# A change to a kernel

A Trainium2 kernel in Tile. Each change is traced through the code before it is run; then its result is given, and at the end why.

## The inputs

From the reference program:

~~~python
D_MODEL = 1024
BATCH = 1
SEQ = 512
DEPTH = 2
DEC_BATCH = 1
DEC_SEQ = 256
PAST_LEN = 128
HEAD_DIM = 64
N_ATT_HEADS = 8
D_ATT = N_ATT_HEADS * HEAD_DIM
D_CONV = D_MODEL - D_ATT
D_IN = 3 * D_ATT + 2 * D_CONV
CONV_KERNEL = 31
FFN_CONV_KERNEL = 3
D_FF = 2816
DILATED_PATTERNS = ((128, 1), (512, 4), (2048, 16))
N_BUCKETS = 32
REL_MAX_DIST = 1024
EPS = 1e-6
NEG = -1e30
ATT_SCALE = 1.0 / math.sqrt(HEAD_DIM)
kernel_name = "hybrid_dilated_conformer_encoder"
_drawn_inputs = setup_inputs
def setup_inputs(seed: int = 0) -> dict:
    key = jax.random.key(seed)
    ks = jax.random.split(key, 20)
    f32 = jnp.float32
    nrm = lambda k, shape, s: jax.random.normal(k, shape, f32) * s
    return {
        "x_prompt": nrm(ks[0], (BATCH, SEQ, D_MODEL), 1.0),
        "x_sample": nrm(ks[1], (DEC_BATCH, DEC_SEQ, D_MODEL), 1.0),
        "c_prompt": nrm(ks[2], (BATCH, D_MODEL), 1.0),
        "c_sample": nrm(ks[3], (DEC_BATCH, D_MODEL), 1.0),
        "rel_bias": nrm(ks[4], (N_BUCKETS, N_ATT_HEADS), 0.5),
        "norm1_g": 1.0 + nrm(ks[5], (DEPTH, D_MODEL), 0.05),
        "norm2_g": 1.0 + nrm(ks[6], (DEPTH, D_MODEL), 0.05),
        "w_ada": nrm(ks[7], (DEPTH, D_MODEL, 6 * D_MODEL), 0.5 * D_MODEL ** -0.5),
        "b_ada": nrm(ks[8], (DEPTH, 6 * D_MODEL), 0.02),
        "w_in": nrm(ks[9], (DEPTH, D_MODEL, D_IN), D_MODEL ** -0.5),
        "q_norm_g": 1.0 + nrm(ks[10], (DEPTH, HEAD_DIM), 0.05),
        "k_norm_g": 1.0 + nrm(ks[11], (DEPTH, HEAD_DIM), 0.05),
        "conv_dw_w": nrm(ks[12], (DEPTH, CONV_KERNEL, D_CONV), CONV_KERNEL ** -0.5),
        "conv_dw_b": nrm(ks[13], (DEPTH, D_CONV), 0.02),
        "conv_ln_g": 1.0 + nrm(ks[14], (DEPTH, D_CONV), 0.05),
        "conv_ln_b": nrm(ks[15], (DEPTH, D_CONV), 0.02),
        "w_out": nrm(ks[16], (DEPTH, D_MODEL, D_MODEL), D_MODEL ** -0.5),
        "w_up": nrm(ks[17], (DEPTH, D_MODEL, 2 * D_FF), D_MODEL ** -0.5),
        "ffn_dw_w": nrm(ks[18], (DEPTH, FFN_CONV_KERNEL, D_FF), FFN_CONV_KERNEL ** -0.5),
        "w_down": nrm(ks[19], (DEPTH, D_FF, D_MODEL), D_FF ** -0.5),
    }
def setup_inputs(seed=0):
    import zlib
    import numpy as np
    out = dict(_drawn_inputs(seed))
    spreads = {}
    factors = {'rel_bias': 3.025,
     'norm1_g': 4.844,
     'q_norm_g': 8.0,
     'k_norm_g': 8.0,
     'conv_dw_b': 8.0,
     'conv_ln_g': 4.951,
     'conv_ln_b': 8.0}
    for name, (base, spread) in spreads.items():
        noise = np.random.default_rng([zlib.crc32(name.encode()), seed]).standard_normal(out[name].shape)
        drawn = base * np.exp(spread * noise) if base else spread * noise
        out[name] = __import__('jax').numpy.asarray(drawn.astype(out[name].dtype))
    for name, factor in factors.items():
        out[name] = (out[name] * factor).astype(out[name].dtype)
    return out
~~~

## The kernel

This version passes the check below. Parts that the changes do not touch are left out, as marked.

~~~python
import heapq
import math
from contextlib import ExitStack
import numpy as np
import concourse.bass as bass
import concourse.tile as tile
from concourse import mybir
from concourse._compat import with_exitstack
from concourse.masks import make_identity
F32 = mybir.dt.float32
F32R = mybir.dt.float32r
AF = mybir.ActivationFunctionType
ALU = mybir.AluOpType
PSUM = bass.MemoryType.PSUM
P = 128
D = 1024
NT = 768
S0, S1 = 512, 256
GROUPS = ((0, S0), (S0, S1))
L = 2
KD = D // P
HD = 64
NH = 8
DFF = 2816
NF = DFF // P
TAPS = 31
PAD = TAPS // 2
OFF1 = S0 + PAD
UPW = NT + 3 * PAD
ACW = NT + PAD
EPS = 1e-6
BIG = 1e30
CHUNKS = (4, 4, 4, 4, 2, 4)
RAW = 5
ACT = 28
HALF = NT // 2
SEVEN = (6, 1)
SUMS_FROM = (NF, 1)
SUMS_RATE = (0.0, 1.1)
AR = 2
PAIRS = 4
ADA_MIX = (2, 20)
ADA_FFN = (2, 56)
RATES = (0.7, 0.7, 0.5, 0.8)
GAPS = (0.9, 0.9, 0.6)
AT_DELAY = (0.5, 2.5, 2.2, 2.0)
LN_DELAY = (1.6, 2.0, 1.6, 1.0)
QK_DELAY = (3.0, 2.5)
TILE_GAP = (0.8, 0.5)
SUM_DELAY = (1.0, 8.0)
SQ_DELAY = (0.0, 1.0)
LIVE = 5
NORM_ACT = True
class Times:
    def __init__(self):
        self.free = {}
        self.ready = {}
    def of(self, *aps):
        return max([self.ready.get(a.tensor.name, 0.0) for a in aps] or [0.0])
def _width(a):
    return math.prod(list(a.shape)[1:])
class Engine:
    def __init__(self, times, engine, name):
        self.t, self.e, self.name = times, engine, name
        times.free[name] = 0.0
    def cost(self, op, out, ins, kw):
        n = max(_width(out), max([_width(a) for a in ins] or [0]) if op == "tensor_reduce" else 0)
        space = any(a.space == PSUM for a in ins)
        if self.name == "DVE":
            pointer = sum(_width(a) == 1 for a in ins) > 0 and op in ("scalar_tensor_tensor",)
            rate = 0.55 if op in ("tensor_scalar", "tensor_copy", "tensor_scalar_mul") and not space and n >= 64 else 1.042
            return (n * rate + 150 + 65 * pointer + 85 * ("accum_out" in kw)) / 1e3
        if self.name == "ACT":
            fixed = 160 if space else 200
            return (n * 0.833 + fixed + 80 * (not isinstance(kw.get("scale", 1.0), float)) + 190 * ("accum_out" in kw)) / 1e3
        if self.name == "POOL":
            return 2.4 if kw.get("op") == ALU.pow else (n * 2.15 + 200) / 1e3
        return 0.0
    def __getattr__(self, op):
        f = getattr(self.e, op)
        def call(*args, par=1, **kw):
            named = [kw[k] for k in ("out", "accum_out") if isinstance(kw.get(k), bass.AP)]
            ins = [a for k, a in kw.items() if isinstance(a, bass.AP) and k not in ("out", "accum_out")]
            plain = [a for a in args if isinstance(a, bass.AP)]
            outs = named if "out" in kw else plain[:1] + named
            ins += plain if "out" in kw else plain[1:]
            r = f(*args, **kw)
            t = self.t
            start = max(t.free[self.name], t.free["PE"] if self.name != "PE" else 0.0, t.of(*ins))
            if self.name == "PE":
                if op == "transpose":
                    d, late = 0.109, 0.2
                else:
                    m = args[2] if len(args) > 2 else kw["rhs"]
                    n = _width(m)
                    d = (n * 0.4336 + 7 if m.dtype == F32R else max(n * 1.7, 200)) / 1e3 / par
                    late = 0.2
                t.free["PE"] = start + d
                end = start + d + late
            else:
                end = t.free[self.name] = start + self.cost(op, outs[0], ins, kw)
                end += 0.06
            for o in outs:
# ... lines 104 to 107 left out
def encoder(ctx: ExitStack, tc: tile.TileContext, xT, cT, rel_bias, onehot, nlog, wada, wadaT, wada_g2, bada,
# ... lines 109 to 112 left out
    V, S, G = (Engine(times, e, n) for e, n in ((nc.vector, "DVE"), (nc.scalar, "ACT"), (nc.gpsimd, "POOL")))
    pool = lambda name, bufs, **k: ctx.enter_context(tc.tile_pool(name=name, bufs=bufs, **k))
# ... lines 115 to 118 left out
    att = pool("att", 4)
# ... lines 120 to 122 left out
    def at(name):
        return act.tile([P, NT], F32R, tag="act", name=name)
    def af(name):
        return act.tile([P, NT], F32, tag="act", name=name)
    def wide(name, w, kind=F32):
        return act.tile([P, w], kind, tag="wide", name=name, bufs=5)
    def bank(name):
        return psum.tile([P, 512], F32, tag="ps", name=name)
    busy = [0]
    def tmp(name, held=True):
        busy[0] += held
        return att.tile([P, 512], F32, tag="sp", name=name, bufs=6)
    def st(name, n):
        return small.tile([P, n], F32, tag=f"s{n}", name=name)
    clock = [0.0]
    times.free["PE"] = 0.0
    seq = [0]
    due = []
    done = set()
    demand = {}
    side = {"gen": None, "gap": 1.0, "acc": 0.0}
    conv_bg = {"gen": None, "rate": 0.0, "acc": 0.0}
    def after(dt, fn):
        seq[0] += 1
        heapq.heappush(due, (clock[0] + dt, seq[0], fn))
    def task(fn, *aps):
        state = []
        def run():
            if not state:
                state.append(1)
                fn()
        after(max(times.of(*aps) - clock[0], 0.0), run)
        return run
    def run_due():
        while due and due[0][0] <= clock[0]:
            heapq.heappop(due)[2]()
    def conv_step(force=False):
        if conv_bg["gen"] is not None and (force or conv_bg["acc"] >= 0.86):
            conv_bg["acc"] -= 0.86
            if next(conv_bg["gen"], 0) == 0:
                conv_bg["gen"] = None
    def side_step():
        if side["gen"] is not None and next(side["gen"], 0) == 0:
            side["gen"] = None
    def tick(dt, main=True):
        clock[0] += dt
        times.free["PE"] = clock[0]
        run_due()
        if main:
            feed()
        if conv_bg["gen"] is not None:
            conv_bg["acc"] = min(conv_bg["acc"] + dt * conv_bg["rate"], 2.0)
            conv_step()
        if main and side["gen"] is not None:
            side["acc"] = min(side["acc"] + dt, 1.5 * side["gap"])
            if side["acc"] >= side["gap"]:
                side["acc"] -= side["gap"]
                side_step()
    def wait(*keys):
        for key in keys:
            while key not in done:
                if key in demand:
                    demand.pop(key)()
                elif due:
                    t, _, fn = heapq.heappop(due)
                    clock[0] = max(clock[0], t)
                    fn()
                elif side["gen"] is not None:
                    side_step()
                elif conv_bg["gen"] is not None:
                    conv_step(True)
                else:
                    raise RuntimeError(f"nothing left to emit for {key}")
    ident = const.tile([P, P], F32, name="ident")
    make_identity(nc, ident)
    ones = const.tile([P, 1], F32, name="ones")
    V.memset(ones, 1.0)
    mhalf = const.tile([P, 16], F32, name="mhalf")
    V.memset(mhalf, -0.5)
    sel = const.tile([P, 2], F32, name="sel")
# ... lines 203 to 206 left out
    def load_const(name, src):
        t = const.tile(list(src.shape), F32, name=name)
        nc.sync.dma_start(t, src)
        return t
    c_sb = load_const("c_sb", cT)
    sc = const.tile([P, KD, 32], F32, name="sc")
# ... lines 213 to 217 left out
    x = [const.tile([P, NT], F32, name=f"x{j}") for j in range(KD)]
    for j in range(KD):
        nc.sync.dma_start(x[j], xT[:, j, :])
    stream = []
    def ada_items(l, kind, js):
        return [("a", l, kind, j, q) for j in js for q in range(2)]
    def layer_items(l):
        mix = [w_in[l, u] for u in range(20)]
        mix += [w_out[l, u] for u in range(8)]
        ff, u0, f = [], 0, 0
        pend, later = 0, []
        for n, nk in enumerate(CHUNKS):
            hold = nk if n == len(CHUNKS) - 1 else 1
            for i in range(nk):
                ups = [w_up[l, 2 * f], w_up[l, 2 * f + 1]]
                if n < SEVEN[l]:
                    ff += [("w", a) for a in ups]
                else:
                    ff += [("A", ups[0]), ("G", ups[1]), ("S", None)] + later + [("B", None), ("R", None)]
                    later = []
                f += 1
                if i == hold - 1:
                    later = [("w", w_down[l, u0 + q]) for q in range(pend)]
                    u0 += pend
                if n < SEVEN[l] or n == len(CHUNKS) - 1 and i == nk - 1:
                    ff += later
                    later = []
            pend = nk
        ff += [("w", w_down[l, u0 + q]) for q in range(pend)]
        return [("w", a) for a in mix], ff
    def spread(items, extra, first, last):
        out, n = [], 0
        for i, it in enumerate(items):
            out.append(it)
            while n < len(extra) and i >= first + n * (last - first) / len(extra):
                out.append(extra[n])
                n += 1
        return out
# ... lines 256 to 265 left out
    def source(it):
        if it[0] == "a":
            return wada[it[3] + KD * (it[2] == 2), it[4]]
        if it[0] == "d":
            return wada_g2[it[2] - 40] if it[1] == 0 else wadaT[it[1] - 1, it[2]]
        return it[1]
    loaded = []
    state = {"item": 0, "live": 0, "n": 0, "fed": 0.0, "hold": True, "raws": 0}
    ready = []
    held = {}
    def load_ahead(most=RAW):
        while len(loaded) < len(stream):
            it = stream[len(loaded)]
            sums = any(a[0] in "AGSBR" for a in stream[state["item"]:len(loaded) + 1])
            if it[0] in "SBR":
                loaded.append(None)
                continue
            if state["raws"] >= min(most, RAW - sums):
                return
            r = wraw.tile([P, 8 * P], F32, tag="raw", name=f"raw{len(loaded)}")
            nc.sync.dma_start(r, source(it))
            loaded.append(r)
            state["raws"] += 1
    mod = [const.tile([P, 48, 2], F32, name=f"mod{l}") for l in range(L)]
    A = [const.tile([P, 2, KD, 2], F32, name=f"A{l}") for l in range(L)]
    opened = {}
    def ada_rows(ps, w, k0):
        for k in range(w.shape[1]):
            c = 32 * ((k0 + k) % 4)
            nc.tensor.matmul(ps[c:c + 32, :256], sc[:, k0 + k, :], w[:, k, :],
                             start=(k0 + k < 4), stop=(k0 + k >= 4), tile_position=(0, c))
        clock[0] += 0.13 * w.shape[1]
    def ada_columns(l, kind, j, ps):
        r = small.tile([P, 256], F32, tag="ar", name=f"ar{l}{kind}{j}", bufs=AR)
        S.activation(r, ps[:, :256], AF.Copy)
        def second():
            p2 = bank(f"adb{l}{kind}{j}")
            cols = (8 + j, j) if kind == 0 else (32 + j, 24 + j) if kind == 1 else (16 + 2 * j, 17 + 2 * j)
            for i, c in enumerate(cols):
                nc.tensor.matmul(p2[:, 2 * i:2 * i + 2], r[:, i * P:(i + 1) * P], sel, start=True, stop=True)
            for i, c in enumerate(cols):
                V.tensor_scalar_add(mod[l][:, c, :], p2[:, 2 * i:2 * i + 2], bada_sb[:, l, c:c + 1])
            if kind < 2:
                V.tensor_scalar(A[l][:, kind, j, :], mod[l][:, cols[0], :], 1.0, ng_sb[:, l, kind, j:j + 1],
                                        op0=ALU.add, op1=ALU.mult)
            clock[0] += 0.4
            done.add(("mod", l, kind, j))
        after(0.8, second)
    def ada(l, kind, j, q, r):
        if q == 0:
            opened[l, kind, j] = bank(f"ada{l}{kind}{j}")
        ps = opened[l, kind, j]
        ada_rows(ps, r.rearrange("p (k n) -> p k n", k=4), 4 * q)
        if q == 1:
            ada_columns(l, kind, j, ps)
    rows = {}
    def condition_rows():
        for g in range(2):
            t = rows[g] = att.tile([P, 1024], F32, tag="PT", name=f"cr{g}", bufs=3)
            for b in range(2):
                p = bank(f"cr{g}{b}")
                for k in range(4):
                    nc.tensor.transpose(p[:, k * P:(k + 1) * P], sc[:, 4 * b + k, g:g + 1].to_broadcast([P, P]), ident)
                S.activation(t[:, 512 * b:512 * b + 512], p, AF.Copy)
        rows["out"] = att.tile([P, 1024], F32, tag="PT", name="cro", bufs=3)
    def ada_dots(l, t, r):
        if not rows:
            condition_rows()
        for g in range(2):
# ... lines 335 to 347 left out
    def consume():
# ... lines 349 to 362 left out
        else:
# ... lines 364 to 366 left out
            if it[0] == "B":
                state["live"] -= 1
                held["b"] = True
                hi, lo = (whl.tile([P, 4 * P], F32R, tag=f"{c}b", name=f"w{c}{n}", bufs=1) for c in "hl")
            else:
                hi = whl.tile([P, 8 * P], F32R, tag="hi", name=f"wh{n}")
                lo = whl.tile([P, 8 * P], F32R, tag="lo", name=f"wl{n}")
# ... lines 374 to 381 left out
    def whole(n, r, hi, lo, freed=1):
# ... lines 383 to 385 left out
        else:
            def low():
                if n in open_low:
                    open_low.remove(n)
                    S.activation(lo, r, AF.Copy, scale=-1.0)
                    nc.gpsimd.dma_start(out=lo, in_=r, accum_op=ALU.add)
                    state["raws"] -= freed
                    load_ahead()
# ... lines 394 to 396 left out
    def in_turn(n, steps):
        left = list(steps)
        def go():
            if left:
                left.pop(0)[0]()
                if left:
                    after(max(times.of(*left[0][1]) - clock[0], 0.0), go)
        def force():
            while left:
                left.pop(0)[0]()
        low_of[n] = force
        go()
    def split(hi, lo, r):
        return [(lambda: S.activation(hi, r, AF.Copy), (r,)), (lambda: V.tensor_tensor(lo, r, hi.bitcast(F32), op=ALU.subtract), (hi,))]
    def first_block(n, r, hi, lo):
        held["a"] = r
        in_turn(n, split(hi, lo, r))
    def sums(n, r, hi, lo):
        a, g = held["a"], held["g"]
        s = held["s"] = wraw.tile([P, 8 * P], F32, tag="raw", name=f"sum{n}")
        state["raws"] += 1
        def add():
            V.tensor_tensor(s[:, :512], g[:, :512], g[:, 512:], op=ALU.add)
            V.tensor_tensor(s[:, 512:], s[:, :512], a[:, :512], op=ALU.subtract)
        held["sums"] = n
        in_turn(n, [(add, ())] + split(hi, lo, s))
    def last_block(n, r, hi, lo):
        held["last"] = n
        in_turn(n, split(hi[:, :512], lo[:, :512], held["g"][:, 512:]))
# ... lines 426 to 430 left out
        def add():
            V.tensor_tensor(g[:, :512], a[:, :512], g[:, :512], op=ALU.subtract)
            V.tensor_tensor(g[:, 512:], a[:, 512:], s[:, 512:], op=ALU.subtract)
        def freed():
            V.tensor_tensor(lo, g, hi.bitcast(F32), op=ALU.subtract)
            state["raws"] -= 3
            load_ahead()
        in_turn(n, [(add, ())] + split(hi, lo, g)[:1] + [(freed, (hi,))])
    def feed():
        if not state["hold"] and state["item"] < len(stream) and clock[0] - state["fed"] >= (1.3 if stream[state["item"]][0] in "wad" else 0.6):
            kind = stream[state["item"]][0]
            if kind in "adG" or kind == "B" and not held.get("b") or kind != "B" and state["live"] < PAIRS and len(ready) < (2 if kind == "w" and stream[state["item"] - 1][0] in "wad" else 4):
                consume()
    def unit():
        while not ready:
            consume()
        u = ready.pop(0)
        if u[2] in low_of:
            low_of.pop(u[2])()
        return u[:2]
    def release(n=1):
        state["live"] -= n
    def kslices(u):
        return [(u[0][:, k * P:(k + 1) * P], u[1][:, k * P:(k + 1) * P]) for k in range(8)]
    def three(ps, wh, wl, xh, xl, first, last):
        nc.tensor.matmul(ps, wl, xh, start=first, stop=False)
        nc.tensor.matmul(ps, wh, xl, start=False, stop=False)
        nc.tensor.matmul(ps, wh, xh, start=False, stop=last)
    def span(g):
        o, w = GROUPS[g]
        return slice(o, o + w)
# ... lines 462 to 474 left out
    def rowcast(r, n, name):
        p = bank(name)
        for i in range(n):
            nc.tensor.transpose(p[:, i * P:(i + 1) * P], r[:, i:i + 1].to_broadcast([P, P]), ident)
        return p
    def rstd(p, n, scale, name):
        v = st(name + "v", 16)
        V.tensor_scalar(v[:, :n], p, scale, EPS, op0=ALU.mult, op1=ALU.add)
        r = st(name + "r", 16)
        G.tensor_tensor(r[:, :n], v[:, :n], mhalf[:, :n], op=ALU.pow)
        return r
# ... lines 486 to 489 left out
        held = {}
        def add(j):
            sq = tmp(f"sq{tag}{j}", False)
            S.activation(sq[:, :w], x[j][:, span(g)], AF.Square)
            after(SQ_DELAY[1], lambda: gather(j, sq))
        def gather(j, sq):
            if j > 0:
                V.tensor_tensor(sq[:, :w], held["sq"][:, :w], sq[:, :w], op=ALU.add)
            held["sq"] = sq
            if j == KD - 1:
                after(SUM_DELAY[g], sums)
        def sums():
            p = bank(f"ns{tag}")
            for i in range(n):
                nc.tensor.matmul(p[:, i:i + 1], held["sq"][:, i * P:(i + 1) * P], ones, start=True, stop=True)
            clock[0] += 0.2 * n
            r = rstd(p[:, :n], n, 1.0 / D, f"n{tag}")
            after(0.9, lambda: cast(r))
        def cast(r):
            rb = rowcast(r, n, f"nb{tag}")
            clock[0] += 0.11 * n
            for j in range(KD):
                after(0.3 + TILE_GAP[g] * j, lambda j=j: tile_of(j, rb))
        def tile_of(j, rb):
            if hs[j] is None:
                hs[j] = (at(f"h{l}{h}_{j}h"), at(f"h{l}{h}_{j}l"))
            wait(("mod", l, h, j))
            modulate(l, h, j, (g,), hs[j], (rb[:, :w],), G)
# ... lines 518 to 532 left out
    def accumulate(l, gate, ot, g, ps):
        V.scalar_tensor_tensor(x[ot][:, span(g)], ps, mod[l][:, gate + ot, g:g + 1], x[ot][:, span(g)],
                                       op0=ALU.mult, op1=ALU.add)
    def part(l, gate, xs, name):
        nk = len(xs)
        for q in range(nk):
            u = kslices(unit())
            for i in range(8 // nk):
                ot = q * (8 // nk) + i
                (ps,) = product([u[i * nk:(i + 1) * nk]], xs, f"{name}_{ot}")
                for g in range(2):
                    accumulate(l, gate, ot, g, ps[g])
            release()
    def last_part(l, gate, xs, name, nxt, need=None):
        us = []
        for g, (o, w) in enumerate(GROUPS):
            if need:
                wait((need, g))
            add = nxt and square_sums(*nxt[:2], g, nxt[2])
            for ot in range(KD):
                if g == 0 and ot % 2 == 0:
                    us.append(kslices(unit()))
                ps = bank(f"{name}_{ot}{g}")[:, :w]
                for k in range(4):
                    three(ps, *us[ot // 2][4 * (ot % 2) + k], xs[k - 4][0][:, span(g)], xs[k - 4][1][:, span(g)], k == 0, k == 3)
                    tick(3 * (w / 2400 + 0.003))
                accumulate(l, gate, ot, g, ps)
                if nxt:
                    after(SQ_DELAY[0], lambda add=add, ot=ot: add(ot))
                else:
                    nc.sync.dma_start(yT[:, ot, span(g)], x[ot][:, span(g)])
                if g == 1 and ot % 2:
                    release()
    def setup():
        c = {}
        c["qkg"] = qkg_sb
        c["cw"] = load_const("cw_sb", conv_w)
        c["cv"] = load_const("cv_sb", conv_v)
        c["fw"] = load_const("fw_sb", ffn_w)
        qs = const.tile([P, L], F32, name="qs_sb")
        V.tensor_scalar_mul(qs, c["qkg"][:, :, 0], -1.0 / math.sqrt(HD))
        c["qs"] = qs
        return c
    bt = dram.tile([NH, 1024], F32, name="bt")
    def bias_by_distance():
        rb_sb = const.tile([32, NH], F32, name="rb_sb")
# ... lines 579 to 584 left out
            def half(b=b, oh=oh, nl=nl):
                p = bank(f"bt{b}")
                nc.tensor.matmul(p[:NH, :], rb_sb, oh[:32, :512], start=True, stop=True)
                V.scalar_tensor_tensor(nl[:NH, :512], p[:NH, :], -1.0, nl[:NH, :512], op0=ALU.mult, op1=ALU.add)
                nc.sync.dma_start(bt[:, b * 512:(b + 1) * 512], nl[:NH, :512])
            after(12.0 + b, half)
    tables = []
    def bias_table(l, h):
        t = att.tile([P, 896], F32, tag="G", name=f"G{l}_{h}", bufs=3)
        a = bt[h:h + 1, :]
        nc.sync.dma_start(t, bass.AP(tensor=a.tensor, offset=a.offset, ap=[[1, P], [1, 896]]))
        tables.append(t)
    def backward(a):
        (ps, pn), (fs, fn) = a.ap
        return bass.AP(tensor=a.tensor, offset=a.offset + fs * (fn - 1), ap=[[ps, pn], [-fs, fn]])
    def mixer(l, K, hs, nxt):
# ... lines 601 to 607 left out
        def gate_tile(i, pv, pg):
            up[i] = wide(f"up{l}_{i}", UPW)
            nc.gpsimd.memset(up[i][:, 0:PAD], 0.0)
            nc.gpsimd.memset(up[i][:, PAD + S0:OFF1 + PAD], 0.0)
            nc.gpsimd.memset(up[i][:, UPW - PAD:UPW], 0.0)
            for g, (o, w) in enumerate(GROUPS):
                sg = tmp(f"sg{l}{i}{g}", False)
                S.activation(sg[:, :w], pg[g], AF.Sigmoid)
                o2 = PAD + (OFF1 if g else 0)
                V.tensor_tensor(up[i][:, o2:o2 + w], pv[g], sg[:, :w], op=ALU.mult)
            done.add(("up", i))
# ... lines 619 to 632 left out
        def mean(i):
            p = bank(f"lm{l}{i}")
            for c in range(6):
                o = c * P if c < 4 else OFF1 + (c - 4) * P
                nc.tensor.matmul(p[:, c:c + 1], acc[i][:, o:o + P], ones, start=True, stop=True)
            clock[0] += 1.1
            if i == 0:
                V.tensor_scalar_mul(mu[:, :6], p[:, :6], 1.0 / 512)
            else:
                V.scalar_tensor_tensor(mu[:, :6], p[:, :6], 1.0 / 512, mu[:, :6], op0=ALU.mult, op1=ALU.add)
            if i == 3:
                after(0.4, lambda: centre(0))
# ... lines 645 to 651 left out
            def one(i):
                if i < 4:
                    z = acc[i][:, o2:o2 + w]
                    V.tensor_tensor(z, z, mb[:, :w], op=ALU.subtract)
                    sq.append(tmp(f"ls{l}{g}{i}", False))
                    S.activation(sq[i][:, :w], z, AF.Square)
                if i > 1:
                    V.tensor_tensor(sq[i - 1][:, :w], sq[i - 2][:, :w], sq[i - 1][:, :w], op=ALU.add)
                if i < 4:
                    after(LN_DELAY[0] * n / 4, lambda: one(i + 1))
                else:
                    after(LN_DELAY[1], lambda: variance(g, sq[3]))
            one(0)
        def variance(g, sq):
            o, w = GROUPS[g]
            n = w // P
            p2 = bank(f"lv{l}{g}")
            for a in range(n):
                nc.tensor.matmul(p2[:, a:a + 1], sq[:, a * P:(a + 1) * P], ones, start=True, stop=True)
            r = rstd(p2[:, :n], n, 1.0 / 512, f"lr{l}{g}")
            clock[0] += 0.2 * n
            if g == 0:
                after(0.5, lambda: centre(1))
            after(LN_DELAY[2], lambda: scale_shift(g, r))
# ... lines 676 to 713 left out
        def values(hh):
            for hp in (2 * hh, 2 * hh + 1):
                vt[hp] = af(f"v{l}_{hp}")
            def evacuate(pr, ps):
                for i in range(2):
                    S.activation(vt[2 * hh + i][:, pr * 256:(pr + 1) * 256].rearrange("p (a n) -> p a n", a=2),
                                         ps.rearrange("p (a n) -> p a n", a=2)[:, :, i * P:(i + 1) * P], AF.Copy)
            tokens(hh, "v", evacuate)
            done.add(("v", hh))
# ... lines 723 to 732 left out
                def moments():
                    ss = st(f"hs{tag}", 16)
                    V.tensor_reduce(out=ss[:, :8], in_=heads(sq), op=ALU.add, axis=mybir.AxisListType.X)
                    busy[0] -= 1
                    r = rstd(ss[:, :8], 8, 1.0 / HD, f"hr{tag}")
                    after(QK_DELAY[0], lambda: scale(r))
                def scale(r):
                    qn = tmp(f"hn{tag}")
                    V.tensor_tensor(heads(qn), heads(ps), r[:, :8].unsqueeze(2).to_broadcast([P, 8, HD]), op=ALU.mult)
                    after(QK_DELAY[1], lambda: turn(qn))
# ... lines 743 to 757 left out
        def attention():
# ... lines 759 to 768 left out
            def start(n):
# ... lines 770 to 779 left out
                den = small.tile([P, 1], F32, tag="den", name=f"den{tag}")
                def soft():
                    sp = hold["sp"] = tmp(f"sp{tag}")
                    B = tables[base + 2 * hp + s]
                    c0 = 384 - P * i
                    V.tensor_tensor_reduce(out=sp[:, :w], in0=ps[:, :w], in1=backward(B[:, 896 - c0 - w:896 - c0]),
                                                   op0=ALU.add, op1=ALU.min, scale=1.0, scalar=3e38, accum_out=nm)
                    S.activation(sp[:, :w], sp[:, :w], AF.Exp, scale=-1.0, bias=nm, accum_out=den)
                    if last[2 * hp + s] == n and 2 * hp + s + 3 < NH:
                        bias_table(l, 2 * hp + s + 3)
                    after(AT_DELAY[1], normal)
                def normal():
                    sp = hold["sp"]
                    V.reciprocal(den, den)
                    if NORM_ACT:
                        S.activation(sp[:, :w], sp[:, :w], AF.Copy, scale=den)
                    else:
                        V.tensor_scalar_mul(sp[:, :w], sp[:, :w], den)
                    after(AT_DELAY[2], turn)
                def turn():
                    sp = hold["sp"]
                    busy[0] -= 1
                    if qi == 0:
                        pts[hp, g, qh, s] = att.tile([P, 4, 256], F32, tag="PT", name=f"PT{tag}", bufs=3)
                    PT = pts[hp, g, qh, s]
# ... lines 805 to 839 left out
        conv_bg["gen"] = conv_taps()
# ... lines 841 to 869 left out
        for i in range(2 - l, 4):
# ... lines 871 to 874 left out
            gate_tile(i, pv, pg)
        conv_bg["rate"] = RATES[1]
        values(0)
        qk(0, 0)
        qk(0, 1)
        side["gen"] = attention()
        conv_bg["rate"] = RATES[2]
        side["gap"] = GAPS[0]
        qk(1, 0)
# ... lines 884 to 889 left out
        wait(("att", 2), ("att", 3))
        conv_bg["rate"] = RATES[3]
        part(l, 16, cat[2:4], f"pb{l}")
        wait(("conv", 0))
        last_part(l, 16, cat, f"pc{l}", nxt, "conv")
    def ffn(l, K, hs, nxt):
        key = ("h", l, 1)
        def hidden(f, ua, ug):
            gc = af(f"gc{l}_{f}")
            hi, lo = at(f"hh{l}_{f}"), at(f"hl{l}_{f}")
            for g, (o, w) in enumerate(GROUPS):
                z = gc[:, o:o + w]
                w0, w1, w2 = (K["fw"][:, l, f, t:t + 1] for t in range(3))
                S.activation(z, ug[g], AF.Copy, scale=w1)
                V.scalar_tensor_tensor(z[:, 1:], ug[g][:, :w - 1], w0, z[:, 1:], op0=ALU.mult, op1=ALU.add)
                V.scalar_tensor_tensor(z[:, :w - 1], ug[g][:, 1:], w2, z[:, :w - 1], op0=ALU.mult, op1=ALU.add)
                S.activation(z, z, AF.Gelu_apprx_tanh)
                V.tensor_tensor(z, ua[g], z, op=ALU.mult)
            S.activation(hi, gc, AF.Copy)
            G.tensor_tensor(lo, gc, hi.bitcast(F32), op=ALU.subtract)
            return hi, lo
        blocks = {}
        def column(k, c):
            sl = slice(c * HALF, (c + 1) * HALF)
            return hs[k][0][:, sl], hs[k][1][:, sl]
        def token_sums():
            def home(i):
                if i < 5:
                    return wide(f"ts{l}_{i}", NT, F32R)
                if i < 8:
                    return att.tile([P, NT], F32R, tag="G", name=f"ts{l}_{i}", bufs=3)
                if i < 11:
                    return att.tile([P, NT], F32R, tag="PT", name=f"ts{l}_{i}", bufs=3)
                return None
            def keep(i, k, t):
                b = home(4 * i + k)
                if b is None:
                    hi, lo = (att.tile([P, 512], F32R, tag="sp", name=f"ts{l}_{c}", bufs=6)[:, :HALF] for c in "hl")
                else:
                    hi, lo = b[:, :HALF], b[:, HALF:]
                blocks[i, k] = (hi, lo)
                S.activation(hi, t, AF.Copy)
                V.tensor_tensor(lo, t, hi.bitcast(F32), op=ALU.subtract)
            def minus(p, q, name):
                t, u = (tmp(f"{c}{name}", False)[:, :HALF] for c in "tu")
                V.tensor_tensor(t, p[0].bitcast(F32), q[0].bitcast(F32), op=ALU.subtract)
                yield 1
                V.tensor_tensor(u, p[1].bitcast(F32), q[1].bitcast(F32), op=ALU.subtract)
                yield 1
                V.tensor_tensor(t, t, u, op=ALU.add)
                yield 1
                return t
            for k in range(4):
                t = yield from minus(column(k, 1), column(k, 0), f"s1{l}{k}")
                keep(0, k, t)
                yield 1
                p = column(k + 4, 1)
                u = tmp(f"s2{l}{k}", False)[:, :HALF]
                V.tensor_tensor(u, p[0].bitcast(F32), t, op=ALU.subtract)
                yield 1
                V.tensor_tensor(u, u, p[1].bitcast(F32), op=ALU.add)
                yield 1
                keep(1, k, u)
                yield 1
            while any(it[0] == "d" for it in stream[state["item"]:]):
                yield 1
            for k in range(4):
                t = yield from minus(column(k + 4, 1), column(k, 1), f"s3{l}{k}")
                keep(2, k, t)
                yield 1
        def last_sums():
            for k in range(4):
                t, u = (tmp(f"{c}4{l}{k}", False)[:, :HALF] for c in "tu")
                p, q, to = column(k + 4, 0), blocks[1, k], column(k, 1)
                V.tensor_tensor(t, p[0].bitcast(F32), q[0].bitcast(F32), op=ALU.subtract)
                V.tensor_tensor(u, p[1].bitcast(F32), q[1].bitcast(F32), op=ALU.subtract)
                V.tensor_tensor(t, t, u, op=ALU.add)
                S.activation(to[0], t, AF.Copy)
                V.tensor_tensor(to[1], t, to[0].bitcast(F32), op=ALU.subtract)
        def seven(f):
            tag = f"{l}_{f}"
            def add(ps, u, half, xs, first):
                for k in range(4):
                    b = slice((4 * half + k) * P, (4 * half + k + 1) * P)
                    for m, (p, q) in enumerate(((1, 0), (0, 1), (0, 0))):
                        nc.tensor.matmul(ps, u[p][:, b], xs[k][q], start=first and k == 0 and m == 0, stop=k == 3 and m == 2,
                                         skip_group_check=True)
                    tick(3 * (HALF / 2400 + 0.003))
            b11, b21, b22 = ([column(k + 4 * i, c) for k in range(4)] for i, c in ((0, 0), (1, 0), (1, 1)))
            t1, t2, t3 = ([blocks[i, k] for k in range(4)] for i in range(3))
            t4 = [column(k, 1) for k in range(4)]
            left, right = slice(0, HALF), slice(HALF, NT)
            w0, w1, w2 = (K["fw"][:, l, f, t:t + 1] for t in range(3))
            zs = []
            o = {}
            def into(to, bank_, plus):
                if plus is None:
                    S.activation(to, bank_, AF.Copy)
                else:
                    V.tensor_tensor(to, bank_, plus, op=ALU.add)
            def scaled(g):
                c, w = GROUPS[g]
                z = tmp(f"gz{tag}{g}", False)[:, :w]
                o["gz", g] = z
                S.activation(z, o["gv"][:, c:c + w], AF.Copy, scale=w1)
                chain(f"t{g}", lambda: taps(g), z)
            def taps(g):
                c, w = GROUPS[g]
                z, gv = o["gz", g], o["gv"]
                V.scalar_tensor_tensor(z[:, 1:], gv[:, c:c + w - 1], w0, z[:, 1:], op0=ALU.mult, op1=ALU.add)
                V.scalar_tensor_tensor(z[:, :w - 1], gv[:, c + 1:c + w], w2, z[:, :w - 1], op0=ALU.mult, op1=ALU.add)
                chain(f"e{g}", lambda: gelu(g), z)
            def gelu(g):
                S.activation(o["gz", g], o["gz", g], AF.Gelu_apprx_tanh)
            tail = []
            def chain(name, fn, *aps):
                tail.append(task(fn, *aps))
            def settle():
                while tail:
                    tail.pop(0)()
            def times_gelu():
                settle()
                for g, (c, w) in enumerate(GROUPS):
                    V.tensor_tensor(o["av"][:, c:c + w], o["av"][:, c:c + w], o["gz", g], op=ALU.mult)
            def ends():
                hi, lo = at(f"hh{tag}"), at(f"hl{tag}")
                S.activation(hi, o["av"], AF.Copy)
                G.tensor_tensor(lo, o["av"], hi.bitcast(F32), op=ALU.subtract)
                o["out"] = (hi, lo)
            def written(*names):
                for n in names:
                    times.ready[o[n].tensor.name] = clock[0] + 0.25
            def first():
                o["x"], o["y"], o["z"] = (bank(f"{c}{tag}")[:, :HALF] for c in "xyz")
                o["a"] = unit()
                add(o["x"], o["a"], 0, b11, True)
                written("x")
                o["av"] = af(f"av{tag}")
                o["s1"] = task(lambda: into(o["av"][:, left], o["x"], None), o["x"])
            def second():
                add(o["y"], o["a"], 1, b21, True)
                release()
                written("y")
                o["s1"]()
                o["c11"] = task(lambda: into(o["av"][:, left], o["y"], o["av"][:, left]), o["y"])
            def third():
                o["s"] = unit()
                o["s1"]()
                add(o["x"], o["s"], 1, t2, False)
                written("x")
                o["s2"] = task(lambda: into(o["av"][:, right], o["x"], None), o["x"])
            def fourth():
                add(o["z"], o["s"], 0, t1, True)
                release()
                written("z")
                o["s2"]()
                o["b"], o["r"] = unit(), unit()
                add(o["x"], o["r"], 0, t3, False)
                written("x")
                o["gv"] = af(f"gv{tag}")
                def both():
                    into(o["gv"][:, left], o["x"], None)
                    o["c22"] = task(lambda: into(o["gv"][:, right], o["z"], o["gv"][:, left]), o["gv"])
                o["s3"] = task(both, o["x"])
            def fifth():
                o["c11"]()
                add(o["y"], o["b"], 0, t4, True)
                held["b"] = False
                written("y")
                o["s3"]()
                o["c22"]()
                o["c21"] = task(lambda: into(o["gv"][:, left], o["y"], o["gv"][:, left]), o["y"])
            def sixth():
                o["c22"]()
                add(o["z"], o["r"], 1, b22, False)
                release()
                written("z")
                o["c21"]()
                for g in range(2):
                    scaled(g)
                o["c12"] = task(lambda: into(o["av"][:, right], o["z"], o["av"][:, right]), o["z"])
            def last():
                o["c12"]()
                def one():
                    times_gelu()
                    o["e2"] = task(ends, o["av"])
                o["e1"] = task(one, *[o["gz", g] for g in range(2)], o["av"])
            def out():
                o["e1"]()
                o["e2"]()
                return o["out"]
# ... lines 1081 to 1083 left out
        hid = []
        waiting = []
        def finish(n, i, last):
            nonlocal pend, hid
            nk = CHUNKS[n]
            if i == (nk if n == len(CHUNKS) - 1 else 1) - 1 and pend:
                part(l, 40, [h() for h in pend], f"pd{l}_{n}")
            hid.append(last)
            if i == nk - 1:
                pend, hid = hid, []
        before = None
        for n, nk in enumerate(CHUNKS):
            if n == SEVEN[l]:
                while conv_bg["gen"] is not None:
                    conv_step(True)
                last_sums()
            for i in range(nk):
                if f == SUMS_FROM[l]:
                    conv_bg.update(gen=token_sums(), rate=SUMS_RATE[l], acc=0.0)
                if n >= SEVEN[l]:
                    step = seven(f)
                    step[0]()
                    if before:
                        before[2][4]()
                    step[1]()
                    if before:
                        before[2][5]()
                    step[2]()
                    if before:
                        before[2][6]()
                        finish(*before[:2], before[2][7])
                    step[3]()
                    if before:
                        before[2][7]()
                    before = (n, i, step)
                else:
                    if f == 0:
                        us = [kslices(unit()) for _ in range(2)]
# ... lines 1122 to 1124 left out
                        (a,) = product([kslices(unit())], hs, f"a{l}_{f}")
                        release()
                        (g,) = product([kslices(unit())], hs, f"g{l}_{f}")
                        release()
                    pair = hidden(f, a, g)
                    finish(n, i, lambda pair=pair: pair)
                f += 1
        if before:
            before[2][4]()
            before[2][5]()
            before[2][6]()
            finish(*before[:2], before[2][7])
        last_part(l, 40, [h() for h in pend], f"pe{l}", nxt)
    first = []
    def load_first(n):
        while len(first) < min(KD, n):
            j = len(first)
            parts = []
            for q, (k0, k1) in enumerate(((0, 3), (3, 6), (6, 8))):
                t = af(f"ad0{j}{q}").rearrange("p (k n) -> p k n", k=3)
                nc.sync.dma_start(t[:, :k1 - k0, :], wada0[j, k0:k1].rearrange("k p n -> p k n"))
                parts.append((t[:, :k1 - k0, :], k0))
            first.append(parts)
    def ada_first(j):
        load_first(j + 5)
        ps = bank(f"ada00{j}")
        for t, k0 in first[j]:
            ada_rows(ps, t, k0)
        ada_columns(0, 0, j, ps)
# ... lines 1154 to 1158 left out
    def first_norm():
        sq = None
        for j in range(KD):
            t = af(f"sq{j}")
            S.activation(t, x[j], AF.Square)
            if sq is not None:
                V.tensor_tensor(t, sq, t, op=ALU.add)
            sq = t
        p = bank("ns00")
        for i in range(6):
            nc.tensor.matmul(p[:, i:i + 1], sq[:, i * P:(i + 1) * P], ones, start=True, stop=True)
        r = rstd(p[:, :6], 6, 1.0 / D, "n00")
        ada_first(0)
# ... lines 1172 to 1176 left out
    def first_tile(j, rb):
        wait(("mod", 0, 0, j))
        hs[j] = (at(f"h00_{j}h"), at(f"h00_{j}l"))
        modulate(0, 0, j, range(2), hs[j], [rb[:, span(g)] for g in range(2)], V)
# ... lines 1181 to 1185 left out
    K = setup()
# ... lines 1187 to 1192 left out
def _bucket(rel):
    n = -rel
    half = 16
    ret = (n < 0).astype(np.int32) * half
    n = np.abs(n)
    max_exact = half // 2
    large = max_exact + (np.log(np.maximum(n, 1) / max_exact) / np.log(1024 / max_exact)
                         * (half - max_exact)).astype(np.int32)
    large = np.minimum(large, half - 1)
    return (ret + np.where(n < max_exact, n, large)).astype(np.int32)
def _distance_constants():
    d = 511 - np.arange(1024)
    onehot = np.zeros((32, 1024), np.float32)
    onehot[_bucket(d), np.arange(1024)] = 1.0
    count = np.zeros(1024, np.int64)
    for window, dil in ((128, 1), (512, 4), (2048, 16)):
        count += (d % dil == 0) & (np.abs(d) <= (window // (2 * dil)) * dil)
    nlog = np.where(count > 0, -np.log(np.maximum(count, 1)), BIG).astype(np.float32)
    return onehot, np.ascontiguousarray(np.broadcast_to(nlog, (NH, 1024)))
def _tiles(w, nk, nn):
    l, k, n = w.shape
    w = w.reshape(l, k // (P * nk), nk, P, n // nn, nn)
    return np.ascontiguousarray(w.transpose(0, 4, 1, 3, 2, 5)).reshape(l, n // nn, k // (P * nk), P, nk * nn)
def _parts(w, chunks):
    out, k0 = [], 0
    for nk in chunks:
        no = 8 // nk
        c = w[:, k0 * P:(k0 + nk) * P].reshape(L, nk, P, nk, no, P)
        out.append(c.transpose(0, 3, 2, 4, 1, 5).reshape(L, nk, P, 8 * P))
        k0 += nk
    return np.ascontiguousarray(np.concatenate(out, 1))
def _layout(i):
# ... lines 1225 to 1264 left out
def kernel(**inputs):
# ... lines 1266 to 1269 left out
    for name, a in _layout(inputs).items():
        arrays[f"in_{name}"] = a
        args.append(nc.dram_tensor(f"in_{name}", a.shape, mybir.dt.from_np(a.dtype), kind="ExternalInput").ap())
    args.append(nc.dram_tensor("out_y", (P, KD, NT), F32, kind="ExternalOutput").ap())
# ... lines 1274 to 1279 left out
~~~

## The check

Each version is built for the chip and then run in the instruction-level simulator with its race detector on. The run must end, and the outputs must be finite and agree with the reference within bounds. A version can fail by a data race, a semaphore race, a deadlock, NaN or inf, wrong values, a read of memory that it has not written, or a refusal by the build. The simulator fills memory that was never written with NaN and refuses most reads of bytes that still belong to an earlier tile. Tile gives a tile its slot at its first write; tiles of one tag take their slots in the order in which the code first writes them, while other ready work may be reordered; a deadlock over slots is found when the kernel is built. The race detector takes semaphore waits and drains, with what follows from them, as order. Queue order serves between TensorE's matmuls and transposes, except in the row-tile case below; on another engine it does not order a compute instruction's write after an earlier compute instruction's read, whatever the distance. It also counts as data races, when nothing orders them, two engines on one PSUM bank and 32-partition quadrant, reads included; two matmuls from different row tiles of one tiling mode into one bank and quadrant; and two Pool instructions in which different Q7 cores both read or both write the same 16 partitions, the cores being counted from each operand's start partition. A wait on an engine's compute instruction covers its earlier compute instructions. Most reads of SBUF or PSUM bytes last written under another tensor's name are refused, padding included.

## Change 1, to the kernel above

~~~diff
--- before.py
+++ after.py
@@ -33,10 +33,12 @@
 CHUNKS = (4, 4, 4, 4, 2, 4)
 RAW = 5
 ACT = 28
+EARLY = 3.0
+NEAR = 0.8
 HALF = NT // 2
-SEVEN = (6, 1)
+SEVEN = (NF + 1, 6)
 SUMS_FROM = (NF, 1)
-SUMS_RATE = (0.0, 1.1)
+SUMS_RATE = (0.6, 1.1)
 AR = 2
 PAIRS = 4
 ADA_MIX = (2, 20)
@@ -86,7 +88,7 @@
             ins += plain if "out" in kw else plain[1:]
             r = f(*args, **kw)
             t = self.t
-            start = max(t.free[self.name], t.free["PE"] if self.name != "PE" else 0.0, t.of(*ins))
+            start = max(t.free[self.name], t.free["PE"] - EARLY if self.name != "PE" else 0.0, t.of(*ins))
             if self.name == "PE":
                 if op == "transpose":
                     d, late = 0.109, 0.2
@@ -138,6 +140,7 @@
     times.free["PE"] = 0.0
     seq = [0]
     due = []
+    near = [0.0]
     done = set()
     demand = {}
     side = {"gen": None, "gap": 1.0, "acc": 0.0}
@@ -154,7 +157,7 @@
         after(max(times.of(*aps) - clock[0], 0.0), run)
         return run
     def run_due():
-        while due and due[0][0] <= clock[0]:
+        while due and due[0][0] <= clock[0] + near[0]:
             heapq.heappop(due)[2]()
     def conv_step(force=False):
         if conv_bg["gen"] is not None and (force or conv_bg["acc"] >= 0.86):
@@ -230,7 +233,7 @@
             hold = nk if n == len(CHUNKS) - 1 else 1
             for i in range(nk):
                 ups = [w_up[l, 2 * f], w_up[l, 2 * f + 1]]
-                if n < SEVEN[l]:
+                if f < SEVEN[l]:
                     ff += [("w", a) for a in ups]
                 else:
                     ff += [("A", ups[0]), ("G", ups[1]), ("S", None)] + later + [("B", None), ("R", None)]
@@ -239,7 +242,7 @@
                 if i == hold - 1:
                     later = [("w", w_down[l, u0 + q]) for q in range(pend)]
                     u0 += pend
-                if n < SEVEN[l] or n == len(CHUNKS) - 1 and i == nk - 1:
+                if f <= SEVEN[l] or n == len(CHUNKS) - 1 and i == nk - 1:
                     ff += later
                     later = []
             pend = nk
@@ -964,8 +967,11 @@
                 V.tensor_tensor(t, p[0].bitcast(F32), q[0].bitcast(F32), op=ALU.subtract)
                 V.tensor_tensor(u, p[1].bitcast(F32), q[1].bitcast(F32), op=ALU.subtract)
                 V.tensor_tensor(t, t, u, op=ALU.add)
-                S.activation(to[0], t, AF.Copy)
-                V.tensor_tensor(to[1], t, to[0].bitcast(F32), op=ALU.subtract)
+                low = lambda t=t, to=to: V.tensor_tensor(to[1], t, to[0].bitcast(F32), op=ALU.subtract)
+                def high(t=t, to=to, low=low):
+                    S.activation(to[0], t, AF.Copy)
+                    waiting.append(task(low, to[0]))
+                waiting.append(task(high, t))
         def seven(f):
             tag = f"{l}_{f}"
             def add(ps, u, half, xs, first):
@@ -1052,6 +1058,8 @@
                     o["c22"] = task(lambda: into(o["gv"][:, right], o["z"], o["gv"][:, left]), o["gv"])
                 o["s3"] = task(both, o["x"])
             def fifth():
+                while waiting:
+                    waiting.pop(0)()
                 o["c11"]()
                 add(o["y"], o["b"], 0, t4, True)
                 held["b"] = False
@@ -1093,19 +1101,21 @@
                 pend, hid = hid, []
         before = None
         for n, nk in enumerate(CHUNKS):
-            if n == SEVEN[l]:
-                while conv_bg["gen"] is not None:
-                    conv_step(True)
-                last_sums()
             for i in range(nk):
+                if f == SEVEN[l]:
+                    while conv_bg["gen"] is not None:
+                        conv_step(True)
+                    near[0] = NEAR
                 if f == SUMS_FROM[l]:
                     conv_bg.update(gen=token_sums(), rate=SUMS_RATE[l], acc=0.0)
-                if n >= SEVEN[l]:
+                if f >= SEVEN[l]:
                     step = seven(f)
                     step[0]()
                     if before:
                         before[2][4]()
                     step[1]()
+                    if f == SEVEN[l]:
+                        last_sums()
                     if before:
                         before[2][5]()
                     step[2]()
@@ -1134,6 +1144,7 @@
             before[2][5]()
             before[2][6]()
             finish(*before[:2], before[2][7])
+        near[0] = 0.0
         last_part(l, 40, [h() for h in pend], f"pe{l}", nxt)
     first = []
     def load_first(n):
~~~

### Trace

1. The hunks in order.
 - Constants: `EARLY` and `NEAR` are added, `SEVEN` becomes `(23, 6)`, and `SUMS_RATE[0]` becomes 0.6.
 - `Engine.call`: the modelled start uses `free["PE"] - EARLY`.
 - `near` is added, and `run_due` pops up to 0.8 early.
 - `layer_items`: both tests now use `f`.
 - `last_sums`: the high and low halves become tasks in `waiting`; tag `sp` and tiles `hs[0..3]` are touched.
 - `fifth`: drains `waiting`.
 - The `ffn` loop: tests use `f`, `last_sums` moves after `step[1]`, and `near` is set, then cleared before `last_part`.

2. Constants. Layer 0 has `f` from 0 to 21, so `f >= 23` and `f == 22` are never true. `SUMS_RATE[0]` is therefore never used and layer 0 stays ordinary, as with the old `n >= 6`. In layer 1 the seven-product form starts at f=6, which is n=1, i=2, in the middle of a chunk.

3. `EARLY` and `near`. Neither reaches an instruction; both move the moment at which Python emits deferred work. Can a task be emitted before its producer? For the tasks that read x, y and z, `task(fn, *aps)` is called after the producing calls, for example after `add(o["x"], ...)`; `e1` in `last` relies on `settle` instead. The sequence x, s1, x again, s2, x again, s3 is held by `o["s1"]()` in `third` and `o["s2"]()` and `o["s3"]()` in `fourth` and `fifth`. `c11` is forced before `fifth` restarts y, and `c22` before `sixth` adds to z. `c21` is created only after `o["c22"]()`, so gv's left half is read before it changes. Running earlier breaks none of these. In `in_turn`, `left` is popped once per step, so early runs cannot repeat a step. Can `run_due` spin? Each task has a finite list while `near` is set (the retry in `scale_shift` is over by then), so no.

4. Stream order against use, layer 1. `f` is incremented before the flush test.
 - f=0..3: two `w` each, nothing pending.
 - f=4 (n=1, i=0): two `w`; `later` gets 4 w_down; the incremented f is 5 <= 6, so it flushes. The loop runs the ordinary branch, then `finish(1, 0, ...)` calls `part` with the 4 pairs of chunk 0, consuming four units. These agree.
 - f=5: two `w`, 6 <= 6, nothing to flush.
 - f=6: A, G, S, B, R; 7 > 6, no flush, `later` empty.
 - f=8 (n=2, i=0): A, G, S, B, R, then `later` = 4.
 - f=9: A, G, S, 4 w, B, R. The loop takes A in `first`, S in `third`, then `finish(2, 0)` takes four in `part`, then `fourth` takes B and R. They agree.
 - Last, f=21 (n=5, i=3): `hold` is 4, so `later` is flushed after R. The closing code runs `finish(5, 3)`, which calls `part`. The trailing four are for `last_part`, whose `unit()` is called four times.

5. Chunk bookkeeping over the join. f=4 and f=5 append `lambda pair=pair: pair`; f=6 and f=7 append `out` one step late. At `finish(1, 3)`, `pend` becomes four entries, all callable. `before` is None at f=6, and the calls are guarded.

6. Drain at f=6. `while conv_bg["gen"] is not None` could spin if a "d" item remained, since `token_sums` yields while one does and no item is consumed there. The spreading lines (256–265) are left out. The old drain stood at f=4, after eight ordinary items, and needed the same condition; the new one stands 8 items later in a stream with the same prefix. A "d" beyond the first eight would already have hung the passing version, and items are only consumed further by f=6.

7. `act` slots, 28. At f=4: 16 for `hs`, 8 for chunk 0, and gc, hi, lo make 27. `part` then frees 8. At f=8 to 9: 16, plus 8 for f=4..7, plus av8, gv8, av9 is 27. gv8's last readers are the taps, emitted before `ends` writes hi8; with gv8 gone, 26 plus hi8 and lo8 is 28, which fits. gv9 comes in `fourth`, after `part` has read chunk 1's pairs.

8. `last_sums` and the `sp` tag, 6 slots. `keep(2, 3)` has block 11, so `home` returns None and hi and lo sit in two `sp` slots to the end; four remain. Each t now lives until its `low`, and no tick occurs inside `last_sums`. First writes: t0, u0, t1, u1 fill four. u0 dies with the add, so t2 enters; u1 dies, u2 enters; u2 dies, t3 enters. Now t0..t3 hold all four, and u3 must wait for one, though `high(0)` and `low(0)` are emitted after u3's write. Is this a cycle?

9. `high(0)` reads t0 and writes `hs[0][0]`'s right half; `low(0)` reads t0 and that half and writes `hs[0][1]`. Neither is the first write of a tagged tile, so neither waits for a slot. Their other predecessors are readers of those halves: ordinary products to f=5 and `token_sums`, all emitted earlier and none needing u3. First writes within a tag keep code order; other ready work may go ahead. So both can be scheduled while u3 is held, t0 is released, and u3 enters. No cycle, only a delay.

10. Is T4 read before it is complete? `t4 = column(k, 1)` is read only in `fifth`. Its loop `while waiting: waiting.pop(0)()` runs `high`, which appends `low`, and continues until empty. If `run_due` ran `high` first, the `state` guard makes the popped call a no-op and `low` is already in the list. All eight are emitted before `add(o["y"], o["b"], 0, t4, True)`. Bound defaults `t=t, to=to, low=low` keep each k's own tiles.

11. Is the old `column(k, 1)`, k 0..3, needed after the overwrite? `first` and `second` read `column(·, 0)`; b22 is `column(k+4, 1)`; T1, T2, T3 live in `blocks`, finished by the drain. `last_sums` reads `column(k+4, 0)` and `blocks[1, k]`, both untouched. Moving it after `step[1]` exposes no stale operand.

12. gz tiles of f=6 are first written in `sixth`, after the `fifth` drain, and two plus the next two fit in four slots. `waiting` is defined in `ffn` before either closure runs. The engine and dtype of each operand are as in the replaced lines; the ScalarE copy still writes the rounded half.

13. Numbers: two fewer blocks use the seven-product form, so no error term is added. The riskiest new access is u3's slot, closed by `high`/`low` needing no slot; then T4, closed by the drain in `fifth`. The left-out `consume` and `whole` see the same item patterns. The forecast is a pass, with leftover doubt over slot order under the shifted emission times.

Verdict before the run: it passes the check (chance of passing: 82 in 100).

### Result

The version deadlocked.

~~~text
DeadlockException: Deadlock detected!
Tile u413_13604 (needed by I-13606, InstTensorTensor from kernel.py::89) is waiting for a slot of tag 'sp' of pool 'att' (bufs=6); all of that tag's slots are held by t410_13588, t411_13593, t412_13598, t413_13603, ts1_h_12926, ts1_l_12927.
If the tiles on a line above must be live at the same time, raise bufs= for their tag or give some of them another tag.
  line 1285, in kernel: with tile.TileContext(nc) as tc:
~~~

## Trying a fix

Step 8 counted the `sp` slots rightly; step 9 wrongly dismissed the wait. `ts1_h` and `ts1_l` come from `keep(2, 3)` and hold two of six slots until the last block. In `last_sums` each u ends at its add, but the change's deferred `high` and `low` keep t410 to t413 alive. These fill the other four slots when I-13606 first writes u413. Nothing emitted before that write frees a slot: `low` for t410 is emitted only later, by a tick or by `fifth`. The build finds no way forward, so the release cannot be left to that later work. A repair must need at most four `sp` tiles before the deferred tasks are emitted. Summing in place in t drops u and keeps the deferral; forcing `high` and `low` early would undo it.

~~~diff
--- before.py
+++ after.py
@@ -963,9 +963,9 @@
         def last_sums():
             for k in range(4):
-                t, u = (tmp(f"{c}4{l}{k}", False)[:, :HALF] for c in "tu")
+                t = tmp(f"t4{l}{k}", False)[:, :HALF]
                 p, q, to = column(k + 4, 0), blocks[1, k], column(k, 1)
                 V.tensor_tensor(t, p[0].bitcast(F32), q[0].bitcast(F32), op=ALU.subtract)
-                V.tensor_tensor(u, p[1].bitcast(F32), q[1].bitcast(F32), op=ALU.subtract)
-                V.tensor_tensor(t, t, u, op=ALU.add)
+                V.tensor_tensor(t, t, p[1].bitcast(F32), op=ALU.add)
+                V.tensor_tensor(t, t, q[1].bitcast(F32), op=ALU.subtract)
                 low = lambda t=t, to=to: V.tensor_tensor(to[1], t, to[0].bitcast(F32), op=ALU.subtract)
                 def high(t=t, to=to, low=low):
~~~

Four t tiles plus `ts1_h` and `ts1_l` make exactly six, and the next `sp` writes, the gz tiles in `sixth`, come after `fifth` has emitted every `low`. The in-place sum is algebraically the same and rounds in another order, as `token_sums` already does for its second sums. The remaining risk is a slot fault that the first one hid, chiefly the `act` peak of 28 around f=9, or a wrong value from the moved start. Chance of passing: 83 in 100.

The patched version passed the check.

The pass confirms that the deadlock is gone; the patched version was not run on a chip. The patch cures the fault for the check and keeps `high` and `low` deferred. It gives up the separate u: two subtractions and one addition now chain in one t, so the sum can round differently. "must need at most four `sp` tiles" is too strict: a seventh slot, given room, or another tag for some of these tiles could serve too.

## Why change 1 failed

The rule is Tile's: a slot returns only after the last accessor of the tile that holds it. The build applies it and reports a slot that cannot be granted. That the scheduler kept the blocked write ahead of the deferred `low` on VectorE is likely, not printed. Before the change, each round emitted its copy and low half ahead of the next round's t, so no later write waited on deferred work.

On a chip. The build stops while the instructions are being ordered, so no program exists and nothing reaches a chip.

The trace in hindsight. Step 8 had the count right. Step 9 then closed it wrongly: "So both can be scheduled while u3 is held, t0 is released, and u3 enters. No cycle, only a delay." It turned the permission that ready work may be reordered into a guarantee that later work would overtake a blocked write. It argued that `high(0)` and `low(0)` need no slot and that their other predecessors come earlier, which agrees with the printed lines, but never set `low(0)` against u3's write on their shared engine.

The code showed the danger: all twelve VectorE instructions of the four rounds are emitted before any deferred reader, because `last_sums` has no tick. Step 13 rightly named u3's slot as the riskiest access, but repeated the error by taking it as closed. The `act` slots that step 7 counted sufficed, and the stream order of step 4 held, in the passing run of the patched version.

To carry over. When a change defers a tile's last readers past later first writes of the same tag, count the live tiles in emission order, including long-held ones. If the count exceeds `bufs` before the deferred reader that would free a slot is emitted, do not rely on the scheduler moving that reader ahead.
